# A change to a kernel

A Trainium2 kernel in raw Bass. Each change is traced through the code before it is run; then its result is given, and at the end why.

## The inputs

From the reference program:

~~~python
D_MODEL = 2048
BATCH = 1
SEQ = 256
DEPTH = 2
DEC_BATCH = 8
DEC_SEQ = 1
PAST_LEN = 2048
PAGE_SIZE = 128
RET_HEADS = 8
RET_HEAD_DIM = 128
RET_WIDTH = RET_HEADS * RET_HEAD_DIM
CONV_CH = D_MODEL - RET_WIDTH
MIX_WIDTH = RET_WIDTH + CONV_CH
CONV_K = 31
P_DIM = 256
RET_CHUNK = 128
ROPE_BASE = 10000.0
EPS = 1e-6
IN_COLS = 4 * RET_WIDTH + 3 * CONV_CH
SPLITS = (RET_WIDTH, 2 * RET_WIDTH, 3 * RET_WIDTH, 4 * RET_WIDTH,
          4 * RET_WIDTH + CONV_CH, 4 * RET_WIDTH + 2 * CONV_CH)
kernel_name = "hymba_retention_conformer_step"
_drawn_inputs = setup_inputs
def setup_inputs(seed: int = 0) -> dict:
    key = jax.random.key(seed)
    ks = jax.random.split(key, 24)
    f32 = jnp.float32
    nrm = lambda k, shape, s: jax.random.normal(k, shape, f32) * s
    gain = lambda k, shape: 1.0 + 0.02 * jax.random.normal(k, shape, f32)
    return {
        "x_prompt": nrm(ks[0], (BATCH, SEQ, D_MODEL), 1.0),
        "x_sample": nrm(ks[1], (DEC_BATCH, DEC_SEQ, D_MODEL), 1.0),
        "state_ret": nrm(ks[2], (DEPTH, DEC_BATCH, RET_HEADS, RET_HEAD_DIM, RET_HEAD_DIM), 0.05),
        "state_conv": nrm(ks[3], (DEPTH, DEC_BATCH, CONV_K - 1, CONV_CH), 0.5),
        "p_prompt": nrm(ks[4], (DEPTH, BATCH, SEQ, P_DIM), 1.0),
        "p_sample": nrm(ks[5], (DEPTH, DEC_BATCH, DEC_SEQ, P_DIM), 1.0),
        "w_in": nrm(ks[6], (DEPTH, D_MODEL, IN_COLS), D_MODEL ** -0.5),
        "w_out": nrm(ks[7], (DEPTH, MIX_WIDTH, D_MODEL), MIX_WIDTH ** -0.5),
        "g_ret": gain(ks[8], (DEPTH, RET_WIDTH)),
        "w_dw": nrm(ks[9], (DEPTH, CONV_K, CONV_CH), CONV_K ** -0.5),
        "b_dw": nrm(ks[10], (DEPTH, CONV_CH), 0.01),
        "g_cn": gain(ks[11], (DEPTH, CONV_CH)),
        "b_cn": nrm(ks[12], (DEPTH, CONV_CH), 0.01),
        "w_pw2": nrm(ks[13], (DEPTH, CONV_CH, CONV_CH), CONV_CH ** -0.5),
        "b_pw2": nrm(ks[14], (DEPTH, CONV_CH), 0.01),
        "g_pre": gain(ks[15], (DEPTH, D_MODEL)),
        "g_post": gain(ks[16], (DEPTH, D_MODEL)),
        "w_ple": nrm(ks[17], (DEPTH, P_DIM, D_MODEL), P_DIM ** -0.5),
        "g_ple": gain(ks[18], (DEPTH, D_MODEL)),
        "w_ple_gate": nrm(ks[19], (DEPTH, D_MODEL, D_MODEL), D_MODEL ** -0.5),
    }
def setup_inputs(seed=0):
    import zlib
    import numpy as np
    out = dict(_drawn_inputs(seed))
    spreads = {}
    factors = {'g_ret': 52.244,
     'b_dw': 4.937,
     'g_cn': 75.985,
     'b_cn': 151.718,
     'b_pw2': 103.993,
     'g_post': 8.339,
     'g_ple': 13.16}
    for name, (base, spread) in spreads.items():
        noise = np.random.default_rng([zlib.crc32(name.encode()), seed]).standard_normal(out[name].shape)
        drawn = base * np.exp(spread * noise) if base else spread * noise
        out[name] = __import__('jax').numpy.asarray(drawn.astype(out[name].dtype))
    for name, factor in factors.items():
        out[name] = (out[name] * factor).astype(out[name].dtype)
    return out
~~~

## The kernel

This version passes the check below. Parts that the changes do not touch are left out, as marked.

~~~python
import numpy as np
import concourse.bass as bass
from concourse import mybir
from contextlib import ExitStack
import itertools
F32 = mybir.dt.float32
F32R = mybir.dt.float32r
ACT = mybir.ActivationFunctionType
ALU = mybir.AluOpType
AX = mybir.AxisListType
P = 128
DEPTH, D_MODEL, SEQ, DEC, PAST = 2, 2048, 256, 8, 2048
HEADS, CONV, TAPS, P_DIM = 8, 1024, 31, 256
EPS = 1e-6
R = SEQ + DEC
KT = D_MODEL // P
# ... lines 17 to 20 left out
SLAB = KT * P
RING, RAW = 4, 2
T_C, T_H, T_G, T_W, T_O, T_EA, T_M, T_EB, T_T, TILES = 0, 16, 48, 56, 64, 78, 86, 88, 96, 112
S_C, S_H, S_G, S_W, S_O, S_EA, S_M, S_T, SLABS = 0, 16, 48, 56, 60, 74, 75, 77, 93
V_PRE, V_POST, V_PLE, V_RET, V_BDW, V_GCN, V_BCN, V_BPW, V_DW = 0, 16, 32, 48, 56, 64, 72, 80, 88
# ... lines 26 to 30 left out
K_END = K_GAM + HEADS
K_MASK = K_END + HEADS
# ... lines 33 to 35 left out
def constants():
# ... lines 37 to 47 left out
    row = np.arange(P)
    for h in range(HEADS):
        for chunk in range(2):
            c[:, K_KDEC + 2 * h + chunk] = np.exp(-log_g[h] * (row + P * chunk)) * P ** -0.5
            c[:, K_GE + 3 * h + chunk] = EPS * np.exp(-2 * log_g[h] * (row + P * chunk))
        c[:, K_GE + 3 * h + 2] = EPS
        c[:, K_GAM + h] = np.exp(log_g[h])
        c[:, K_END + h] = np.exp(log_g[h] * (SEQ - 1))
    c[:, K_MASK:K_MASK + DEC] = (row[:, None] % DEC) == np.arange(DEC)[None, :]
    return c
OUT_FIRST, PLE_HALF = 14, 8
H_GROUPS = 8
def tile_done_at(l, t):
    return t + (TILES * l + 1)
BANKS = 4
QW = 72
def bank_free_at(l, quad):
    return quad + (TILES // BANKS * l + 1)
def read_out_at(l, quad):
    return quad + (TILES // BANKS * l + 2)
class Signals:
    def __init__(self, nc):
        self.vecs_in = nc.alloc_semaphore("vecs_in")
# ... lines 71 to 74 left out
        self.state_in = nc.alloc_semaphore("state_in")
        self.state_out = nc.alloc_semaphore("state_out")
        self.sprompt_out = nc.alloc_semaphore("sprompt_out")
        self.scp_out = nc.alloc_semaphore("scp_out")
        self.scs_out = nc.alloc_semaphore("scs_out")
        self.y_out = nc.alloc_semaphore("y_out")
        self.hi_ready = nc.alloc_semaphore("hi_ready")
        self.lo_ready = nc.alloc_semaphore("lo_ready")
        self.tile_done = nc.alloc_semaphore("tile_done")
        self.xhi_ready = nc.alloc_semaphore("xhi_ready")
        self.xin_ready = nc.alloc_semaphore("xin_ready")
        self.chi_ready = nc.alloc_semaphore("chi_ready")
        self.c_ready = nc.alloc_semaphore("c_ready")
        self.phi_ready = nc.alloc_semaphore("phi_ready")
        self.pin_ready = nc.alloc_semaphore("pin_ready")
        self.rhi_ready = nc.alloc_semaphore("rhi_ready")
        self.ret_ready = nc.alloc_semaphore("ret_ready")
        self.cohi_ready = nc.alloc_semaphore("cohi_ready")
# ... lines 93 to 125 left out
        self.silu_ready = nc.alloc_semaphore("silu_ready")
# ... lines 127 to 137 left out
        self.sprompt_ready = nc.alloc_semaphore("sprompt_ready")
# ... lines 139 to 153 left out
def build(nc, ctx, x_t, p_t, s_ret, s_conv, vecs_d, consts_d, w_in, w_pw, w_out, w_ple, w_gate,
# ... lines 155 to 157 left out
    def sb(name, shape, dt=F32, at=None):
        size = int(np.prod(shape[1:])) * 4
        where = cursor[0] if at is None else at
        if at is None:
# ... lines 162 to 166 left out
    whi = sb("whi", [P, RING, SLAB], F32R)
    wlo = sb("wlo", [P, RING, SLAB], F32R)
# ... lines 169 to 172 left out
    c_buf = sb("c_buf", [P, CT, R], at=sb_at["b_hi"][0] + CT * R * 4)
    gc_buf = sb("gc_buf", [P, CT, R], at=sb_at["b_lo"][0] + CT * R * 4)
    c_lo = sb("c_lo", [P, CT, R], F32R, at=sb_at["c_buf"][0])
    pb_hi = sb("pb_hi", [P, SLAB], F32R, at=sb_at["c_buf"][0])
    pb_raw = sb("pb_raw", [P, SLAB], at=sb_at["gc_buf"][0])
    pb_lo = sb("pb_lo", [P, SLAB], F32R, at=sb_at["gc_buf"][0])
    e_sq = sb("e_sq", [P, 2, 2, R], at=sb_at["a_lo"][0] + (CT + PT) * R * 4)
    e_sum = sb("e_sum", [P, 2, R], at=sb_at["e_sq"][1])
# ... lines 181 to 194 left out
    m_buf = sb("m_buf", [P, KT, R], at=work)
    e_buf = sb("e_buf", [P, KT, R], at=sb_at["m_buf"][1])
    u_buf = sb("u_buf", [P, CT, UW], at=work)
    ln_sq = sb("ln_sq", [P, CT, R], at=work)
    c_hi = sb("c_hi", [P, CT, R], F32R, at=work)
    ust = sb("ust", [P, CT, TAPS, DEC], at=sb_at["u_buf"][1])
    s_new = sb("s_new", [P, DEC * P], at=sb_at["u_buf"][1])
    heads_at = sb_at["ust"][1]
    sprod = sb("sprod", [P, CT // 2, DEC, TAPS], at=heads_at)
    cursor[0] = heads_at
    vbd = sb("vbd", [P, DEC, P], F32R)
# ... lines 206 to 224 left out
    assert sb_at["sprod"][1] <= sb_at["vbd"][1]
    def sm(name, at, n):
        return small[:, at:at + n]
    st, rs = sm("st", 0, 3), sm("rs", 4, 3)
    rx3, r2 = sm("rx3", 8, 3), sm("r2", 12, 2)
    kk = small[:, 16:32].rearrange("p (h c) -> p h c", c=2)
    eg = small[:, 32:56].rearrange("p (h c) -> p h c", c=3)
    rs8 = small[:, 80:96].rearrange("p (a b) -> p a b", a=2)
    bn = sm("bn", 96, 18)
    mv = small[:, 116:122].rearrange("p (c s) -> p c s", s=2)
    var_t, sc_t, nb_t, minus_mean = (small[:, 124 + 4 * i:127 + 4 * i] for i in range(4))
    minus_half = sm("minus_half", 140, 3)
    held = sm("held", 156, 1)
    accum_all = nc.alloc_psum_tensor("accum_all", [P, BANKS, 512], F32)
    ps = [nc.alloc_psum_tensor(f"ps{i}", [P, 512], F32) for i in range(BANKS, 8)]
    accum = [accum_all[:, b, :] for b in range(BANKS)]
    ps_tr, ps_po, ps_s0, ps_s1 = ps
    ident = cst[:, K_ID:K_ID + P]
    tri = cst[:, K_TRI:K_TRI + P]
    s = Signals(nc)
    raw_in = [nc.alloc_semaphore("raw_even_in"), nc.alloc_semaphore("raw_odd_in")]
    acc_free = [nc.alloc_semaphore(f"acc_{b}_free") for b in range(BANKS)]
# ... lines 247 to 255 left out
    def vec(l, at, n=1):
        return vecs[:, l, bass.ds(at, n)]
    def wide(ap, shape):
        return ap.unsqueeze(1).to_broadcast(shape)
    def rows(t, tile, n=1):
        return t[:, :, :].rearrange("p k r -> p (k r)")[:, bass.ds(tile * R, n * R)]
    block = ctx.enter_context(nc.Block())
    @block.sync
    def _(sp):
        def load(l, slab, j, src, first_row, first=False):
            if not first:
                sp.wait_ge(s.lo_ready, slab + (SLABS * l - 1))
            side = (SLABS * l + j) % RAW
            sp.dma_start(raw[:, side, :], src[bass.ds(first_row, P), :]).then_inc(raw_in[side], 16)
        def load_x(g):
            sp.dma_start(x[:, 4 * g:4 * g + 4, :], x_t[:, 4 * g:4 * g + 4, :]).then_inc(s.x_in[g], 16)
        for l in range(DEPTH):
            in_row = 56 * l
            for j in range(4):
                for g in {(0, 0): (0,), (0, 1): (1, 2, 3)}.get((l, j), ()):
                    load_x(g)
                load(l, S_C + j, j, w_in, P * (in_row + (40, 32)[j % 2] + j // 2), first=l == 0 and j < RAW)
            with sp.Fori(1, 4) as i:
                for j in range(4):
                    load(l, 4 * i + (S_C + j), j, w_in, P * (2 * i + (in_row + (40, 32)[j % 2] + j // 2)))
            with sp.Fori(0, HEADS) as h:
                for j in range(4):
                    load(l, 4 * h + (S_H + j), j, w_in, P * (h + (in_row + HEADS * j)))
            with sp.Fori(0, 2) as i:
                for j in range(4):
                    load(l, 4 * i + (S_G + j), j, w_in, P * (4 * i + (in_row + 48 + j)))
            for j in range(4):
                load(l, S_W + j, j, w_pw, P * (4 * l + j))
            with sp.Fori(0, 3) as i:
# ... lines 290 to 296 left out
            with sp.Fori(0, 4) as i:
# ... lines 298 to 300 left out
            sp.wait_ge(s.xnew, KT * (DEPTH - 1) + 4 * i + 4)
            sp.dma_start(y_t[:, 4 * i:4 * i + 4, :], x[:, 4 * i:4 * i + 4, :]).then_inc(s.y_out, 16)
        sp.wait_ge(s.state_out, 16 * HEADS * DEPTH)
        sp.wait_ge(s.sprompt_out, 16 * HEADS * DEPTH + 1)
        sp.wait_ge(s.scp_out, 16 * DEPTH)
        sp.wait_ge(s.scs_out, 16 * DEPTH)
        sp.wait_ge(s.y_out, 16 * 4)
    @block.tensor
    def _(pe):
        def gemm(l, quad, bank, slab, j, at, k_tiles, operands, k_wait=None, among={}, fresh=True, weights=None):
            slot = (SLABS * l + j) % RING
            w_hi, w_lo = weights or (whi[:, slot, :], wlo[:, slot, :])
            pe.wait_ge(acc_free[bank], bank_free_at(l, quad))
            if fresh:
                pe.wait_ge(s.lo_ready, slab + (SLABS * l + 1))
            for k in range(k_tiles):
                if k_wait:
                    k_wait(k)
                if k in among:
                    among[k]()
                w = at + P * k
                hi, lo = operands(k)
                pe.matmul(accum[bank][:, 0:R], w_hi[:, w:w + P], hi, start=k == 0, stop=False)
                pe.matmul(accum[bank][:, 0:R], w_hi[:, w:w + P], lo, start=False, stop=False)
                mm = pe.matmul(accum[bank][:, 0:R], w_lo[:, w:w + P], hi, start=False, stop=k == k_tiles - 1)
            mm.then_inc(s.tile_done, 1)
        in_a = lambda k: (a_hi[:, k, :], a_lo[:, k, :])
        in_b = lambda k: (b_hi[:, k, :], b_lo[:, k, :])
        in_c = lambda k: (c_hi[:, k, :], c_lo[:, k, :])
        mixed = lambda k: in_b(k) if k < HEADS else in_a(k - HEADS)
        in_p = lambda k: in_a(CT + k)
        def stat_sum(l, k, *bufs):
            bank = stat_bank(k)
            for c, r in enumerate((0, P, R - P)):
                for n, buf in enumerate(bufs):
                    mm = pe.matmul(bank[:, c:c + 1], buf[:, r:r + P], ones[:, 0:1], start=n == 0,
                                   stop=n == len(bufs) - 1)
            mm.then_inc(s.sum_done, 1)
        def stat_bcast(l, k):
            pe.wait_ge(s.stat_rs, stat_at(l, k))
            bank = stat_bank(k)
            column = lambda c: rs[:, c:c + 1].to_broadcast([P, P])
            pe.matmul(bank[:, 0:P], column(0), ident, start=True, stop=True)
            pe.matmul(bank[:, P:2 * P], column(1), ident, start=True, stop=True)
            pe.matmul(bank[:, 2 * P:R], column(2), cst[:, K_ID + P - DEC:K_ID + P], start=True,
# ... lines 346 to 359 left out
        def ret_values(l, h):
# ... lines 361 to 370 left out
            blocks = vbd[:, :, :].rearrange("p b v -> p (b v)")
# ... lines 372 to 374 left out
        def ret_samples(l, h):
            pe.wait_ge(s.snew_ready, h + (HEADS * l + 1))
            for b in range(DEC):
                mm = pe.matmul(ps_s1[0:QW, 0:P], q_diag[:, b, :], s_new[:, b * P:(b + 1) * P], start=b == 0,
# ... lines 379 to 385 left out
        def three_tiles(l, tile, slab, operands, k_wait, behind):
            step = KT // H_GROUPS
            for g, t in itertools.product(range(H_GROUPS), range(3)):
                slot = (SLABS * l + slab + t) % RING
                if g == 0:
                    pe.wait_ge(acc_free[t], bank_free_at(l, tile // BANKS))
                    pe.wait_ge(s.lo_ready, slab + (SLABS * l + t + 1))
                if t == 0:
                    k_wait(g)
                for k in range(step * g, step * g + step):
                    w, out = slice(P * k, P * k + P), accum[t][:, 0:R]
                    hi, lo = operands(k)
                    pe.matmul(out, whi[:, slot, w], hi, start=k == 0, stop=False)
                    pe.matmul(out, whi[:, slot, w], lo, start=False, stop=False)
                    mm = pe.matmul(out, wlo[:, slot, w], hi, start=False, stop=k == KT - 1)
                if g == H_GROUPS - 1:
                    mm.then_inc(s.tile_done, 1)
                if t == 2 and g in behind:
                    behind[g]()
        def head(l, h, prev, turn):
            for j in range(4):
                gemm(l, h + T_H // BANKS, j, 4 * h + (S_H + j), j, 0, KT, in_a)
                if turn and j == 0:
                    ret_turn(l, h - 2)
                if prev and j < 3:
                    (ret_scores, ret_values, ret_samples)[j](l, h - 1)
        def sum_x():
            if l:
                pe.wait_ge(s.xsq_used, KT * l)
                stat_sum(l, ST_X, acc[3 * l % 2])
            else:
                pe.wait_ge(s.sq0_added, 4)
                stat_sum(l, ST_X, *(e_buf[:, k, :] for k in range(4)))
        for l in range(DEPTH):
            if l == 0:
                pe.wait_ge(s.consts_set, 1)
            for j in range(4):
                gemm(l, 0, j, S_C + j, j, 0, KT, in_a,
                     k_wait=(lambda k: pe.wait_ge(s.xin_ready, KT * l + k + 1)) if j == 0 else None,
                     among={1: {4 if l else 13: sum_x}, 2: {2 if l else 8: lambda: stat_bcast(l, ST_X)}}.get(j, {}))
            with pe.Fori(1, 4) as i:
                for j in range(4):
                    gemm(l, i, j, 4 * i + (S_C + j), j, 0, KT, in_a)
            pe.wait_ge(s.consts_in, 16)
            head(l, 0, False, False)
            head(l, 1, True, False)
            with pe.Fori(2, HEADS) as h:
                head(l, h, True, True)
            def mean_over_channels():
                pe.wait_ge(s.ln_summed, 2 * l + 1)
                pe.wait_ge(s.p_ready, HEADS * (l + 1))
                pe.matmul(ps_po[:, 0:R], ones_mean[:, :], acc[(3 * l + 1) % 2][:, :], start=True,
# ... lines 438 to 441 left out
                stat_sum(l, ST_LN, acc[3 * l % 2])
            def last_values():
                pe.wait_ge(s.ln_centered, l + 1)
                ret_values(l, 7)
            among = {1: {12: mean_over_channels}, 2: {2: last_values},
                     3: {2: lambda: ret_samples(l, 7), 8: variance_sum},
                     4: {9: lambda: stat_bcast(l, ST_LN), 14: lambda: ret_turn(l, 7)}}
            for t in range(CT):
                gemm(l, (T_G + t) // BANKS, t % BANKS, S_G + t, t % 4, 0, KT, in_a, among=among.get(t, {}))
                if t == 0:
                    ret_turn(l, 6)
                    ret_scores(l, 7)
            for j in range(4):
                for e in range(2):
                    gemm(l, (T_W + 2 * j) // BANKS, (2 * j + e) % BANKS, S_W + j, j, e * CT * P, CT, in_c, fresh=e == 0,
                         k_wait=(lambda k: pe.wait_ge(s.c_ready,
                                                      3 * l + (1, 1, 2, 2, 3, 3, 3,
                                                              3)[k])) if j == 0 and e == 0 else None)
            pe.wait_ge(s.ln_scaled, 2 * l + 2)
            for j in range(4):
                gemm(l, T_O // BANKS, j, S_O + j, j, 0, KT, mixed,
                     k_wait=(lambda k: pe.wait_ge(s.ret_ready, HEADS * l + k + 2) if k < HEADS
                             else pe.wait_ge(s.cout_ready, CT * l + k - HEADS + 1)) if j == 0 else None)
            with pe.Fori(1, 3) as i:
                for j in range(4):
                    gemm(l, i + T_O // BANKS, j, 4 * i + (S_O + j), j, 0, KT, mixed)
            def out_tile(n, tile):
                gemm(l, tile // BANKS, tile % BANKS, S_O + tile - T_O if n < OUT_FIRST else S_M + n - OUT_FIRST,
# ... lines 470 to 473 left out
            for e in range(PLE_HALF):
                gemm(l, (T_EA + e) // BANKS, (T_EA + e) % BANKS, S_EA, S_EA, e * PT * P, PT, in_p, fresh=e == 0)
# ... lines 476 to 478 left out
            for e in range(PLE_HALF):
                gemm(l, (T_EB + e) // BANKS, (T_EB + e) % BANKS, 0, 0, e * PT * P, PT, in_p, fresh=False,
                     weights=(pb_hi, pb_lo))
# ... lines 482 to 493 left out
            gemm(l, T_T // BANKS, 3, S_T + 3, S_T + 3, 0, KT, in_b)
            with pe.Fori(1, 4) as i:
                for j in range(4):
                    gemm(l, i + T_T // BANKS, j, 4 * i + (S_T + j), S_T + j, 0, KT, in_b)
            pe.wait_ge(s.bcast_read, spread_at(l, ST_E))
    @block.scalar
    def _(act):
        def next_hi(l, body, j, tile):
            slot, side = (SLABS * l + j) % RING, (SLABS * l + j) % RAW
            act.wait_ge(raw_in[side], body * 32 + 16 * ((SLABS * l + j + 4) // RAW + 1))
            act.wait_ge(s.tile_done, tile_done_at(l, tile))
            nc.scalar.activation(whi[:, slot, :], raw[:, side, :], ACT.Copy).then_inc(s.hi_ready, 1)
        def conv_in(l, i):
            for j in range(4):
                ct = 2 * i + j // 2
                if j % 2 == 0:
                    next_hi(l, i, j, 4 * i + j)
                    act.wait_ge(acc_free[j], read_out_at(l, i))
                    nc.scalar.activation(tmp[2][:, :], tmp[0][:, :], ACT.Tanh, scale=0.5).then_inc(s.tanh_ready, 1)
                else:
                    next_hi(l, i, j, 4 * i + j)
                    act.wait_ge(s.u_ready, ct + (CT * l + 1))
                    ust_flat = ust[:, :, :, :].rearrange("p c k b -> p (c k b)")
                    nc.scalar.activation(ust_flat[:, bass.ds(ct * (TAPS * DEC) + PAD * DEC, DEC)],
                                         u_flat[:, bass.ds(ct * UW + PAD + SEQ,
                                                           DEC)], ACT.Copy).then_inc(s.ust_ready, 1)
        def ret_rows(l, h):
            kcol = lambda chunk: small[:, bass.ds((h - 1) * 2 + (16 + chunk), 1)]
            act.wait_ge(s.scores_done, h + HEADS * l)
            nc.scalar.activation(vrow[:, :], ps_tr[:, 0:2 * P], ACT.Copy)
            nc.scalar.activation(krow[:, 0:P], ps_tr[:, 2 * P:3 * P], ACT.Copy, scale=kcol(0))
            nc.scalar.activation(krow[:, P:2 * P], ps_tr[:, 3 * P:4 * P], ACT.Copy, scale=kcol(1))
            nc.scalar.activation(stack[0:32, :], ps_s1[0:32, 0:P], ACT.Copy).then_inc(s.rows_ready, 1)
            for b in range(DEC):
                block_of_b = nc.scalar.activation(vbd[0:32, b, :], ps_s1[0:32, P:2 * P], ACT.Copy,
                                                  scale=cst[0:32, K_MASK + b:K_MASK + b + 1])
            block_of_b.then_inc(s.vbd_ready, 1)
        def ret_prompt_state(l, h):
# ... lines 532 to 534 left out
            nc.scalar.activation(s_prompt[:, :], ps_tr[:, 0:P], ACT.Copy,
                                 scale=cst[:, bass.ds((h - 1) + K_END, 1)]).then_inc(s.sprompt_ready, 1)
            act.wait_ge(s.sprompt_ready, n)
            act.dma_start(sp_out[bass.ds(n * P - P, P), :], s_prompt[:, :]).then_inc(s.sprompt_out, 16)
        def gate_silu(l, h):
            n = h + HEADS * l
            act.wait_ge(acc_free[3], read_out_at(l, h + (T_H // BANKS - 1)))
            act.wait_ge(s.rt_ready, n)
            nc.scalar.activation(sg[:, :], gz[:, :], ACT.Silu).then_inc(s.sg_ready, 1)
        def head(l, h, prev, turn):
# ... lines 545 to 547 left out
            act.wait_ge(s.tile_done, tile_done_at(l, 4 * h + T_H))
            if prev or l:
                act.wait_ge(s.rope_done, n)
            nc.scalar.activation(zs[:, 0, :], accum[0][:, 0:R], ACT.Copy)
            nc.scalar.activation(zw[0:64, 0, :], accum[0][64:P, 0:R], ACT.Copy)
            nc.scalar.activation(zw[64:P, 0, :], accum[0][0:64, 0:R], ACT.Copy).then_inc(acc_free[0], 1)
            if prev:
                ret_rows(l, h)
            next_hi(l, 4 + h, 0, 4 * h + T_H)
            act.wait_ge(s.tile_done, tile_done_at(l, 4 * h + (T_H + 1)))
            nc.scalar.activation(zs[:, 1, :], accum[1][:, 0:R], ACT.Copy)
            nc.scalar.activation(zw[0:64, 1, :], accum[1][64:P, 0:R], ACT.Copy)
            nc.scalar.activation(zw[64:P, 1, :], accum[1][0:64, 0:R], ACT.Copy).then_inc(acc_free[1], 1)
# ... lines 561 to 566 left out
            next_hi(l, 4 + h, 1, 4 * h + (T_H + 1))
            act.wait_ge(s.tile_done, tile_done_at(l, 4 * h + (T_H + 2)))
            nc.scalar.activation(vt[:, :], accum[2][:, 0:R], ACT.Copy).then_inc(acc_free[2], 1)
            if prev:
                ret_samples_out(l, h)
            act.wait_ge(s.kv_ready, n + 1)
            nc.scalar.activation(stack_cols[:, 0, 0:2, :], wide(ks[:, :], [P, 2, DEC]), ACT.Copy)
            nc.scalar.activation(stack_cols[:, 1, 0:4:2, :], wide(vs[:, :], [P, 2, DEC]),
                                 ACT.Copy).then_inc(s.stack_hi_ready, 1)
            next_hi(l, 4 + h, 2, 4 * h + (T_H + 2))
            next_hi(l, 4 + h, 3, 4 * h + (T_H + 3))
            if prev:
                state_in(l, h)
        def state_in(l, h):
            n = h + HEADS * l
            act.wait_ge(s.sample_out_done, n)
            act.wait_ge(s.state_out, 16 * n)
            act.dma_start(s_new[:, :], s_ret[bass.ds(n * P, P), :]).then_inc(s.state_in, 16)
        def ret_samples_out(l, h):
            n = h + HEADS * l
            act.wait_ge(s.snew_ready, n)
            act.dma_start(ss_out[bass.ds(n * P - P, P), :], s_new[:, :]).then_inc(s.state_out, 16)
        def ret_normalise(l, h):
            act.wait_ge(s.ret_rs, h + HEADS * l)
            for chunk in range(2):
                nc.scalar.activation(og[:, chunk, :], ps_po[:, chunk * P:(chunk + 1) * P], ACT.Identity,
                                     bias=nb_t[:, chunk:chunk + 1], scale=sc_t[:, chunk:chunk + 1])
            nc.scalar.activation(og[0:DEC, 2, :], ps_s1[0:DEC, 0:P], ACT.Identity,
                                 bias=nb_t[0:DEC, 2:3], scale=sc_t[0:DEC, 2:3]).then_inc(s.og_ready, 1)
        def ret_round(l, h):
            act.wait_ge(s.rt_ready, h + (HEADS * l + 1))
            nc.scalar.activation(rows(b_hi, h - 1), rt[:, :], ACT.Copy).then_inc(s.rhi_ready, 1)
        def channel_silu(l, c):
            act.wait_ge(s.ln_scaled, 2 * l + 1 + c // 4)
            nc.scalar.activation(c_buf[:, c, :], c_buf[:, c, :], ACT.Silu, bias=vec(l, V_BCN + c),
                                 scale=vec(l, V_GCN + c)).then_inc(s.silu_ready, 1)
# ... lines 603 to 605 left out
        def first_hi(j):
            act.wait_ge(raw_in[j % RAW], 16 * (j // RAW + 1))
            nc.scalar.activation(whi[:, j, :], raw[:, j % RAW, :], ACT.Copy).then_inc(s.hi_ready, 1)
        act.wait_ge(s.vecs_in, 16)
        for g in range(4):
            act.wait_ge(s.x_in[g], 16)
            for k in range(4 * g, 4 * g + 4):
                nc.scalar.activation(a_hi[:, k, :], x[:, k, :], ACT.Copy,
                                     scale=vec(0, V_PRE + k)).then_inc(s.xhi_ready, 1)
# ... lines 615 to 622 left out
        for l in range(DEPTH):
# ... lines 624 to 630 left out
            with act.Fori(0, 4) as i:
# ... lines 632 to 643 left out
            act.dma_start(s_new[:, :], s_ret[HEADS * l * P:(HEADS * l + 1) * P, :]).then_inc(s.state_in, 16)
            act.wait_ge(s.zeros_set, l + 1)
            head(l, 1, True, False)
            with act.Fori(2, HEADS) as h:
                head(l, h, True, True)
            for t in range(CT):
# ... lines 650 to 661 left out
                act.wait_ge(acc_free[t % BANKS], read_out_at(l, (T_G + t) // BANKS))
# ... lines 663 to 670 left out
                next_hi(l, 12 + t // 4, t % 4, T_G + t)
                for part, c0, c1 in {4: ((0, 0, 2), (1, 2, 4)), 5: ((2, 4, 8),)}.get(t, ()):
# ... lines 673 to 675 left out
                    nc.scalar.activation(c_hi[:, c0:c1, :], c_buf[:, c0:c1, :], ACT.Copy).then_inc(s.chi_ready, 1)
            act.wait_ge(s.tile_done, tile_done_at(l, T_W - 1))
            act.wait_ge(s.p_in, 16 * (l + 1))
            nc.scalar.activation(a_hi[:, CT:CT + PT, :], p_in[:, :, :], ACT.Copy).then_inc(s.phi_ready, 1)
            for j in range(4):
                for e in range(2):
                    act.wait_ge(acc_free[(2 * j + e) % BANKS], read_out_at(l, (T_W + 2 * j) // BANKS))
                    nc.scalar.activation(a_hi[:, 2 * j + e, :], gc_buf[:, 2 * j + e, :],
                                         ACT.Copy).then_inc(s.cohi_ready, 1)
                next_hi(l, 14, j, T_W + 2 * j + 1)
            act.wait_ge(s.state_out, 16 * HEADS * (l + 1))
# ... lines 687 to 689 left out
            def m_out(n, tile, bank):
                act.wait_ge(s.tile_done, tile_done_at(l, tile))
                act.wait_ge(s.msq_used, out_squares_used(l, n - 1))
                nc.scalar.activation(sq[:, bank % 2, :], accum[bank][:, 0:R], ACT.Square).then_inc(s.msq_ready, 1)
                nc.scalar.activation(rows(m_buf, n), accum[bank][:, 0:R], ACT.Copy,
                                     scale=vec(l, n + V_POST)).then_inc(acc_free[bank], 1)
            def e_out(pair):
                tile = T_EA + 2 * pair if 2 * pair < PLE_HALF else T_EB + 2 * pair - PLE_HALF
                bank = tile % BANKS
# ... lines 699 to 701 left out
                both = accum_all[:, bank:bank + 2, 0:R]
                nc.scalar.activation(e_sq[:, pair % 2, :, :], both, ACT.Square).then_inc(acc_free[bank + 1], 1)
                nc.scalar.activation(e_buf[:, 2 * pair:2 * pair + 2, :], both, ACT.Copy).then_inc(acc_free[bank], 1)
            def h_hi(g):
# ... lines 706 to 708 left out
                nc.scalar.activation(b_hi[:, 2 * g:2 * g + 2, :], x[:, 2 * g:2 * g + 2, :],
                                     ACT.Copy).then_inc(s.hhi_ready, 1)
            with act.Fori(0, 3) as i:
# ... lines 712 to 715 left out
            nc.scalar.activation(pb_hi[:, :], pb_raw[:, :], ACT.Copy).then_inc(s.pbhi_ready, 1)
# ... lines 717 to 737 left out
            def gate_tanh(i, j):
# ... lines 739 to 742 left out
                nc.scalar.activation(tmp[j % 2][:, :], accum[j][:, 0:R], ACT.Tanh, scale=0.5).then_inc(acc_free[j], 1)
            def next_x(t, side):
# ... lines 745 to 747 left out
                nc.scalar.activation(rows(a_hi, t), rows(x, t), ACT.Copy,
                                     scale=vec(l + 1, t + V_PRE)).then_inc(s.xhi_ready, 1)
# ... lines 750 to 757 left out
            with act.Fori(1, 3) as i:
# ... lines 759 to 774 left out
    @block.vector
    def _(dve):
        v = nc.vector
        dw = lambda l, at: vecs[:, l, bass.ds(at + V_DW, 1)]
        def lo(l, body, j):
            slot, side = (SLABS * l + j) % RING, (SLABS * l + j) % RAW
            dve.wait_ge(s.hi_ready, body * 4 + (SLABS * l + j + 1))
            v.tensor_tensor(wlo[:, slot, :], raw[:, side, :], whi[:, slot, :].bitcast(F32),
                            ALU.subtract).then_inc(s.lo_ready, 1)
        def x_lo(l, t):
            dve.wait_ge(s.xhi_ready, t + (KT * l + 1))
            v.scalar_tensor_tensor(rows(a_lo, t), rows(x, t), vec(l, t + V_PRE), rows(a_hi, t).bitcast(F32),
                                   ALU.mult, ALU.subtract).then_inc(s.xin_ready, 1)
        def stat_scale(l, k, width):
            dve.wait_ge(s.sum_done, stat_at(l, k))
            v.tensor_scalar(st, stat_bank(k)[:, 0:3], 1.0 / width, EPS, ALU.mult, ALU.add).then_inc(s.stat_scaled, 1)
        def stat_read(l, k, dst, by=1.0):
            dve.wait_ge(s.bcast_done, stat_at(l, k))
            bank = stat_bank(k)
            v.tensor_scalar(dst[:, :], bank[:, 0:R], by, None, ALU.mult).then_inc(s.bcast_read, 1)
        def factors(l):
            at = 5 * l
# ... lines 797 to 801 left out
            dve.wait_ge(s.rfac_step, at + 4)
# ... lines 803 to 815 left out
        def conv_u(l, i, j):
# ... lines 817 to 819 left out
            v.scalar_tensor_tensor(u_flat[:, bass.ds(ct * UW + PAD, R)], tmp[2][:, :], 1.0, tmp[1][:, :], ALU.add,
                                   ALU.mult).then_inc(s.u_ready, 1)
        def taps(l, done, ct, k0, k1, first, last):
            done = done + TAPS_DONE * l
            even = c_flat[:, bass.ds(ct * R, SEQ)]
            odd = tmp[3][:, 0:SEQ]
            for m in range(first, last):
                src = u_flat[:, bass.ds(ct * UW + (k0 + m), SEQ)]
                w = dw(l, ct * TAPS + (k0 + m))
                if m == 0 and k0 == 0:
                    dve.wait_ge(s.u_ready, ct + (CT * l + 1))
                    v.tensor_scalar(even, src, w, vec(l, ct + V_BDW), ALU.mult, ALU.add).then_inc(s.tap_done, 1)
                elif m == 0:
                    dve.wait_ge(s.tap_done, done)
                    v.scalar_tensor_tensor(even, src, w, even, ALU.mult, ALU.add).then_inc(s.tap_done, 1)
# ... lines 835 to 837 left out
                else:
                    out = odd if m % 2 else even
                    dve.wait_ge(s.tap_done, done + (m - 1))
                    v.scalar_tensor_tensor(out, src, w, out, ALU.mult, ALU.add).then_inc(s.tap_done, 1)
            if last == k1 - k0:
                dve.wait_ge(s.tap_done, done + (k1 - k0))
                v.tensor_tensor(even, even, odd, ALU.add).then_inc(s.tap_done, 1)
# ... lines 845 to 855 left out
        def sample_sums(l, half):
            dve.wait_ge(s.sconv_step, 5 * l + 2 * half + 1)
            n = CT // 2 * DEC
            v.tensor_reduce(r_t[:, half * n:half * n + n], sprod[:, :, :, :].rearrange("p c b k -> p (c b) k"), AX.X,
                            ALU.add).then_inc(s.sconv_step, 1)
            if half:
                dve.wait_ge(s.sconv_step, 5 * l + 4)
                bias = vecs[:, l, V_BDW:V_BDW + CT].unsqueeze(2).to_broadcast([P, CT, DEC])
                v.tensor_tensor(c_buf[:, :, SEQ:R], r_t[:, 0:CT * DEC].rearrange("p (c b) -> p c b", c=CT), bias,
                                ALU.add).then_inc(s.sconv_step, 1)
        def ret_scores(l, h):
            dve.wait_ge(s.scores_done, h + HEADS * l)
            kcol = lambda chunk: small[:, bass.ds((h - 1) * 2 + (16 + chunk), 1)]
# ... lines 869 to 872 left out
        def ret_state(l, h):
            n = h + HEADS * l
            gamma = cst[:, bass.ds((h - 1) + K_GAM, 1)]
            dve.wait_ge(s.values_done, n)
            dve.wait_ge(s.state_in, 16 * n)
            v.scalar_tensor_tensor(s_new[:, 0:4 * P], s_new[:, 0:4 * P], gamma, ps_s0[:, :], ALU.mult, ALU.add)
            v.scalar_tensor_tensor(s_new[:, 4 * P:8 * P], s_new[:, 4 * P:8 * P], gamma, ps_s1[:, :], ALU.mult,
                                   ALU.add).then_inc(s.snew_ready, 1)
            v.bn_stats(bn[:, 0:6], ps_po[:, 0:P])
            v.bn_stats(bn[:, 6:12], ps_po[:, P:2 * P]).then_inc(s.bn_done, 1)
        def ret_stats(l, h):
# ... lines 884 to 892 left out
            v.tensor_tensor(var_t, mv[:, :, 1], small[:, bass.ds((h - 1) * 3 + 32, 3)], ALU.add)
# ... lines 894 to 905 left out
        def head(l, h, prev, turn, beside):
            n = h + HEADS * l
            body = 5 + h
# ... lines 909 to 913 left out
            lo(l, body, 0)
            dve.wait_ge(acc_free[1], read_out_at(l, h + T_H // BANKS))
# ... lines 916 to 922 left out
            v.tensor_tensor(qk[:, :, :], zs[:, :, :], zw[:, :, :], ALU.add).then_inc(s.rope_done, 1)
# ... lines 924 to 926 left out
            lo(l, body, 1)
            dve.wait_ge(acc_free[2], read_out_at(l, h + T_H // BANKS))
# ... lines 929 to 939 left out
            v.tensor_tensor(stack_cols[:, 1, 1:4:2, :], wide(vs[:, :], [P, 2, DEC]),
                            stack_cols[:, 1, 0:4:2, :].bitcast(F32), ALU.subtract).then_inc(s.stack_in, 1)
            if prev:
                ret_stats(l, h)
            beside[3]()
            lo(l, body, 2)
            dve.wait_ge(s.tile_done, tile_done_at(l, 4 * h + (T_H + 3)))
            dve.wait_ge(s.sg_ready, n + 1)
            v.tensor_tensor(gz[:, :], accum[3][:, 0:R], r_x[:, :], ALU.mult).then_inc(acc_free[3], 1)
            lo(l, body, 3)
        def parts(l, segments):
            one_by_one = [(seg, m) for seg in segments for m in range(seg[3] - seg[2])]
            count = len(one_by_one)
            def run(j):
                for seg, m in one_by_one[count * j // 4:count * (j + 1) // 4]:
                    taps(l, *seg, m, m + 1)
            return [lambda j=j: run(j) for j in range(4)]
        u_flat = u_buf[:, :, :].rearrange("p c r -> p (c r)")
# ... lines 958 to 975 left out
        for g in range(4):
            for k in range(4 * g, 4 * g + 4):
                x_lo(0, k)
            if g == 0:
                lo(0, 0, 0)
        lo(0, 0, 1)
        for g in range(1, 4):
            dve.wait_ge(s.sq0_ready, g + 1)
            dve.wait_ge(s.sq0_added, g)
            v.tensor_tensor(e_buf[:, 0:4, :], e_buf[:, 0:4, :], e_buf[:, 4 * g:4 * g + 4, :],
                            ALU.add).then_inc(s.sq0_added, 1)
        lo(0, 0, 2)
        dve.wait_ge(s.consts_in, 16)
        for l in range(DEPTH):
# ... lines 990 to 993 left out
            lo(l, 0, 3)
            lo(l, 1, 0)
# ... lines 996 to 998 left out
            conv_a(l, 0, 1)
            lo(l, 1, 1)
            factors(l)
            conv_u(l, 0, 1)
            conv_b(l, 0, 2)
            taps(l, 0, 0, 0, CONV_0, 0, CONV_0 // 2)
            lo(l, 1, 2)
            conv_a(l, 0, 3)
            lo(l, 1, 3)
            conv_u(l, 0, 3)
            taps(l, 0, 0, 0, CONV_0, CONV_0 // 2, CONV_0)
            seen = CONV_C + 1
            with dve.Fori(1, 4) as i:
                beside = parts(l, [((i - 1) * seen + (CONV_0 + 1), i, 0, CONV_C)])
                for j in range(4):
                    (conv_b, conv_a)[j % 2](l, i, j)
                    beside[j]()
                    lo(l, 1 + i, j)
                    if j % 2:
                        conv_u(l, i, j)
            at = [CONV_0 + 1 + 3 * seen]
            def segment(ct, k0, k1):
                at[0] += k1 - k0 + 1
                return (at[0] - (k1 - k0 + 1), ct, k0, k1)
            conv_0 = parts(l, [segment(0, CONV_0, CONV_H0)])
            samples = (lambda: sample_products(l, 0), lambda: sample_sums(l, 0),
                       lambda: sample_products(l, 1), lambda: sample_sums(l, 1))
# ... lines 1026 to 1028 left out
            start, stride = at[0], TAPS + CONV_2 + 3
            with dve.Fori(0, 2) as i:
# ... lines 1031 to 1034 left out
            at[0] += 2 * stride
            head(l, 6, True, True, parts(l, [segment(3, CONV_C, TAPS), segment(6, CONV_2, CONV_3)]))
            head(l, 7, True, True, parts(l, [segment(6, CONV_3, TAPS), segment(7, CONV_2, TAPS)]))
            assert at[0] == TAPS_DONE
            def channel_sum(src, dst):
                v.tensor_reduce(dst[:, :], src[:, :, :].rearrange("p c r -> p r c"), AX.X,
                                ALU.add).then_inc(s.ln_summed, 1)
            def gate_in(t):
                dve.wait_ge(s.tile_done, tile_done_at(l, T_G + t))
                if t >= 2:
                    dve.wait_ge(s.gc_ready, CT * l + t)
                v.tensor_tensor(tmp[t % 2][:, :], accum[t % BANKS][:, 0:R], r_x[:, :],
                                ALU.mult).then_inc(acc_free[t % BANKS], 1)
# ... lines 1048 to 1056 left out
            lo(l, 13, 0)
# ... lines 1058 to 1062 left out
            lo(l, 13, 1)
            gate_in(2)
            stat_scale(l, ST_LN, CONV)
            lo(l, 13, 2)
            ret_stats(l, 8)
            gate_in(3)
            lo(l, 13, 3)
# ... lines 1070 to 1079 left out
            lo(l, 14, 0)
            gate_in(5)
            lo(l, 14, 1)
# ... lines 1083 to 1087 left out
            lo(l, 14, 2)
            gate_in(7)
            dve.wait_ge(s.gc_ready, CT * (l + 1) + 1)
            for j in range(4):
                for e in range(2):
                    c = 2 * j + e
                    dve.wait_ge(s.tile_done, tile_done_at(l, T_W + c))
                    v.scalar_tensor_tensor(gc_buf[:, c, :], accum[c % BANKS][:, 0:R], vec(l, V_BPW + c),
                                           gc_buf[:, c, :], ALU.add, ALU.mult).then_inc(acc_free[c % BANKS], 1)
                    if e == 0 and j:
                        lo(l, 15, j - 1)
                if j == 0:
                    lo(l, 14, 3)
# ... lines 1101 to 1108 left out
            lo(l, 15, 3)
            with dve.Fori(0, 3) as i:
                for j in range(4):
                    lo(l, 16 + i, j)
# ... lines 1113 to 1115 left out
            for j in range(4):
                lo(l, 19, j)
# ... lines 1118 to 1124 left out
            def add_m(g):
                dve.wait_ge(s.h_step, 2 * H_GROUPS * l + 2 * g + 1)
                v.tensor_tensor(group(x, g), group(x, g), group(m_buf, g), ALU.add).then_inc(s.h_step, 1)
# ... lines 1128 to 1131 left out
            for g in range(H_GROUPS):
                if g == H_GROUPS - 1:
                    dve.wait_ge(acc_free[(T_M + 1) % BANKS], read_out_at(l, (T_M + 1) // BANKS))
# ... lines 1135 to 1139 left out
            lo(l, 20, 0)
            def gate_mul(t, i, j):
                side = j % 2
                dve.wait_ge(acc_free[j], read_out_at(l, i + T_T // BANKS))
                v.scalar_tensor_tensor(tmp[2 + side][:, :], tmp[side][:, :], 1.0, rows(e_buf, t), ALU.add,
                                       ALU.mult).then_inc(s.gate_step, 1)
            def gate_add(t, side):
                dve.wait_ge(s.gate_step, t + (KT * l + 1))
                v.scalar_tensor_tensor(rows(x, t), tmp[2 + side][:, :], vec(l, t + V_PLE), rows(x, t), ALU.mult,
                                       ALU.add).then_inc(s.xnew, 1)
            def gate_tiles(i, last_body=False):
# ... lines 1151 to 1153 left out
                for j in range(4):
# ... lines 1155 to 1159 left out
                    if not last_body or (j < 2 and not last):
                        lo(l, i + (20 + (j + 1) // 4), (j + 1) % 4)
# ... lines 1162 to 1165 left out
            with dve.Fori(1, 3) as i:
                gate_tiles(i)
            gate_tiles(3, last_body=True)
            if not last:
                x_lo(l + 1, KT - 1)
                lo(l + 1, 0, 2)
    @block.gpsimd
    def _(pool):
        def add(buf, square, first, used):
            if first:
                nc.gpsimd.tensor_copy(buf, square).then_inc(used, 1)
            else:
                nc.gpsimd.tensor_tensor(buf, buf, square, ALU.add).then_inc(used, 1)
        def add_out(l, n):
            pool.wait_ge(s.msq_ready, KT * l + n + 1)
            pool.wait_ge(s.msq_used, out_squares_used(l, n))
            add(acc[(3 * l + 1) % 2][:, :], sq[:, n % 2, :], n == 0, s.msq_used)
        def add_ple(l, pair):
            tile = T_EA + 2 * pair if 2 * pair < PLE_HALF else T_EB + 2 * pair - PLE_HALF
            pool.wait_ge(acc_free[tile % BANKS + 1], read_out_at(l, tile // BANKS))
            if pair:
                pool.wait_ge(s.esq_used, PLE_HALF * l + pair)
            add(e_sum[:, :, :], e_sq[:, pair % 2, :, :], pair == 0, s.esq_used)
        def add_x(l, n):
# ... lines 1190 to 1192 left out
            add(acc[(3 * l + 1) % 2][:, :], sq[:, n % 2, :], n == 0, s.xsq_used)
        def root(l, k):
            pool.wait_ge(s.stat_scaled, stat_at(l, k))
            nc.gpsimd.tensor_tensor(rs, st, minus_half, ALU.pow).then_inc(s.stat_rs, 1)
        def ret_root(l, h):
            n = h + HEADS * l
            pool.wait_ge(s.stat_ready, n + 1)
            nc.gpsimd.tensor_tensor(sc_t, var_t, minus_half, ALU.pow).then_inc(s.pool_step, 1)
            pool.wait_ge(s.pool_step, n + 1)
            nc.gpsimd.tensor_tensor(nb_t, minus_mean, sc_t, ALU.mult).then_inc(s.ret_rs, 1)
# ... lines 1203 to 1208 stand in the diff
            with pool.Fori(0, HEADS - 1) as h:
                ret_root(l, h)
            root(l, ST_LN)
            ret_root(l, HEADS - 1)
            pool.wait_ge(s.mean_done, l + 1)
            pool.wait_ge(s.sum_done, stat_at(l, ST_LN))
            for n in range(OUT_FIRST):
                add_out(l, n)
            for pair in range(4):
                add_ple(l, pair)
# ... lines 1219 to 1226 left out
def kernel(x_prompt, x_sample, state_ret, state_conv, p_prompt, p_sample, w_in, w_out, g_ret, w_dw,
# ... lines 1228 to 1239 left out
    a = {k: np.asarray(w) for k, w in dict(
        x_prompt=x_prompt, x_sample=x_sample, state_ret=state_ret, state_conv=state_conv, p_prompt=p_prompt,
        p_sample=p_sample, w_in=w_in, w_out=w_out, g_ret=g_ret, w_dw=w_dw, b_dw=b_dw, g_cn=g_cn, b_cn=b_cn,
# ... lines 1243 to 1249 left out
    ins = {
# ... lines 1251 to 1256 left out
        "w_in": slabs(a["w_in"], KT, 1),
# ... lines 1258 to 1282 left out
~~~

## The check

Each version is built for the chip and then run in the instruction-level simulator with its race detector on. The run must end, and the outputs must be finite and agree with the reference within bounds. A version can fail by a data race, a semaphore race, a deadlock, NaN or inf, wrong values, a read of memory that it has not written, or a refusal by the build. The simulator fills memory that was never written with NaN and refuses most reads of bytes that still belong to an earlier tile.

## Change 1, to the kernel above

~~~diff
--- before.py
+++ after.py
@@ -1203,6 +1203,7 @@
         for l in range(DEPTH):
             root(l, ST_X)
             pool.wait_ge(s.sconv_step, 5 * (l + 1))
+            nc.gpsimd.dma_start(vbd[:, :, :].rearrange("p a b -> p (a b)"), s_new[:, :], accum_op=ALU.add).then_inc(s.state_out, 0 + 16)
             nc.gpsimd.memset(vbd[:, :, :].bitcast(F32), 0.0)
             nc.gpsimd.memset(stack[:, :].bitcast(F32), 0.0)
             nc.gpsimd.memset(og[:, 2, :], 0.0).then_inc(s.zeros_set, 1)
~~~

### Trace

1. The diff has one hunk, in the `pool` program, once per layer. After `pool.wait_ge(s.sconv_step, 5 * (l + 1))` it adds a DMA on the gpsimd queue. The source is `s_new[:, :]` (F32, [128, 1024]) and the destination is `vbd` flattened to [128, 1024] (F32R), with `accum_op=ALU.add` and +16 on `s.state_out`. The `memset` of `vbd`, the two further memsets and `zeros_set` follow unchanged.

2. Shapes and engine. `vbd` is [P, DEC, P] = 8*128 = 1024 elements and `s_new` is DEC*P = 1024, so the counts agree. Both tensors are in SBUF, and the operation accumulates from F32 into F32R. The Trainium skill's DMA page ties both accumulate and cast to the GpSimd queue, which is the issuer here. It does not say whether the two combine. No printed line shows a refusal.

3. Which bytes are these? `s_new` is placed `at=sb_at["u_buf"][1]`, the same start as `ust`. `ust` holds 8*31*8 = 1984 words, so the DMA's 1024 source words are the first part of `ust` at this point. `vbd` is first allocated after `cursor[0] = heads_at`, where `sprod` also starts. `sprod` is 4*8*31 = 992 words, against 1024 for `vbd`.

4. Is the source written, and is the accumulate's read of the destination covered? The wait at l=0 is `sconv_step >= 5`, which `sample_sums(l, 1)` reaches with its last increment, so the products in `sprod` are finished. Words 0 to 991 of `vbd` therefore hold products. Words 992 to 1023 have no printed writer before the first memset in layer 0. An accumulate reads its destination, so by the printed lines it may meet unwritten bytes there. The lines that fill the rest of `ust` are left out. This is a second possible fault, and it lies inside the same DMA.

5. Does anything order the DMA before the next instruction? The next line is `nc.gpsimd.memset(vbd[:, :, :].bitcast(F32), 0.0)`. Between the two there is no `wait_ge`. The DMA's only completion signal is `s.state_out`, and the pool program shows no wait on it near here. A DMA on the Pool queue is only issued in queue order. Its descriptors are run by the SDMA engines, and by the Trainium skill's DMA page the data has landed only when the full 16 has arrived. The same page says an accumulate reads its destination and writes it later, with nothing holding the bytes in between. So the memset writes words 0 to 1023 on 128 partitions while the DMA may be reading or writing the same 4096 bytes per partition. The two accesses overlap fully and are unordered, at l=0 and again at l=1.

6. Could a later wait cover it? `zeros_set` is raised by the memset of `og`, not by the DMA. ScalarE waits on `zeros_set >= l + 1` before `head(l, 1, True, False)`, and `ret_rows` then writes `vbd[0:32, b, :]`. That write has no direct wait on the DMA either.

7. Source side. ScalarE issues `act.dma_start(s_new[:, :], s_ret[...])` before its `zeros_set` wait. The waits just before it are left out, but the new DMA's completion is carried only by `state_out`. In layer 0 no printed earlier wait on `state_out` is needed for that load. The load of `s_new` can therefore land while the new DMA is reading those words, which is a second unordered pair.

8. Semaphore counts. `state_out` used to get 16 per head from `ret_samples_out`. `state_in(0, 1)` waits for `16 * n` = 16, meaning store 1 is complete. Now the pool's DMA can supply that 16 while store 1 is still reading `s_new`, and the load for head 1 may overwrite it. In the middle, at n=4, 64 can be met with store 4 unfinished. At the last wait of layer 1, 256 can be met out of 288. This is a wait that different increments can meet. It does not hang, because the counts only run high.

9. Ranking. The memset directly behind the DMA on the same queue is the first conflicting access, it occurs in the first layer, and it is unordered on every schedule. The `s_new` overlap and the ambiguous `state_out` wait come later, in the head phase. The 32 words without a printed writer concern values that the memset is meant to overwrite, so NaN or a refused read is a weaker candidate. The forecast is failure by a data race on `vbd` between the accumulating DMA and the memset.

Verdict before the run: it fails with a data race (chance of passing: 2 in 100).

### Result

The version read memory that it had not written, or went out of bounds.

~~~text
RuntimeError: Attempt to read data for sbuf tensor s_new_86 (id: 43) accessed memory that's potentially conflicting with
  - ust_85 (line 165, 
~~~

## Trying a fix

The message, cut after "(line 165, ", refuses a read of `s_new_86` (id 43) because the bytes conflict with `ust_85`; the 165 belongs to `ust_85`. Both tensors start at `sb_at["u_buf"][1]`. The added `dma_start` waits only for `sconv_step`, when `ust` has been used but nothing orders ScalarE's load of `s_new`. Its accumulate would likewise read `vbd` while `sprod` still holds those bytes. A repair must wait for load `HEADS * l + 1`, zero `vbd` before the accumulate, and wait for the accumulate before the clearing `memset`. Step 8's borrowed `state_out` count needs its own semaphore. Waiting in the pool program before `zeros_set` serves because ScalarE issues the load before it waits there, and head 1 overwrites `s_new` later.

~~~diff
--- before.py
+++ after.py
@@ -79,4 +79,6 @@
         self.scs_out = nc.alloc_semaphore("scs_out")
         self.y_out = nc.alloc_semaphore("y_out")
+        self.vbd_cleared = nc.alloc_semaphore("vbd_cleared")
+        self.vbd_added = nc.alloc_semaphore("vbd_added")
         self.hi_ready = nc.alloc_semaphore("hi_ready")
         self.lo_ready = nc.alloc_semaphore("lo_ready")
@@ -1204,5 +1206,10 @@
             root(l, ST_X)
             pool.wait_ge(s.sconv_step, 5 * (l + 1))
-            nc.gpsimd.dma_start(vbd[:, :, :].rearrange("p a b -> p (a b)"), s_new[:, :], accum_op=ALU.add).then_inc(s.state_out, 0 + 16)
+            nc.gpsimd.memset(vbd[:, :, :].bitcast(F32), 0.0).then_inc(s.vbd_cleared, 1)
+            pool.wait_ge(s.vbd_cleared, l + 1)
+            pool.wait_ge(s.state_in, 16 * (HEADS * l + 1))
+            nc.gpsimd.dma_start(vbd[:, :, :].rearrange("p a b -> p (a b)").bitcast(F32), s_new[:, :],
+                                accum_op=ALU.add).then_inc(s.vbd_added, 16)
+            pool.wait_ge(s.vbd_added, 16 * (l + 1))
             nc.gpsimd.memset(vbd[:, :, :].bitcast(F32), 0.0)
             nc.gpsimd.memset(stack[:, :].bitcast(F32), 0.0)
~~~

The source is read after its load and the destination after its clearing, while the final `memset` and `zeros_set` follow completion. Layer totals of eight loads give waits of 16 and 144 on `state_in`. `state_out` regains its old counts. The F32 view avoids a cast. The remaining risk is a left-out wait that makes ScalarE's load depend on `zeros_set`, which would deadlock, or a left-out DVE ordering that lets `s_new` change early. Both look unlikely. Chance of passing: 86 in 100.

The patched version passed the check.

The patched version passed the check, and was not run on a chip. The patch cures the refused read and keeps the accumulating DMA, whose sum the last `memset` still discards. It gives up adding onto what `sprod` left, and `zeros_set` now waits for a load and for the DMA. The wait on `state_in`, the zeroing of `vbd`, the F32 view and the separate semaphore went in together, so no run proves any of them alone.

## Why change 1 failed

The check's description gives the deciding rule: it "refuses most reads of bytes that still belong to an earlier tile". For most reads, having been written is not enough; the write must be under the name that is read. Before the change the pool program only overwrote `vbd` here. In the printed lines `s_new` is first read in `ret_state`, behind `dve.wait_ge(s.state_in, 16 * n)`.

On a chip the stale read alone would be harmless if the memset surely came last. By the Trainium skill's DMA page only the full completion count shows that data has landed, and the memset waits for none. Sums with `ust` data can therefore land in `vbd` after the zeroing; this was not run.

The trace in hindsight. Step 3 had the deciding fact, "the first part of `ust` at this point", and drew nothing from it. Step 4 opened with "Is the source written" but of the source it said only that the lines filling the rest of `ust` are left out, and it counted only the destination's words. It was assumed that readable bytes at that address suffice. Asking who writes under the name `s_new` before `sconv_step` reaches 5 gives no ordered writer in the printed lines of layer 0.

Step 9 then ranked the memset as the "first conflicting access", although the DMA's own source read is met first. It also called a refused read "a weaker candidate" by weighing only the 32 tail words of `vbd`. Step 4 had passed words 0 to 991 because they hold products, but those were written under the name `sprod`.

The unordered pair on `vbd` in step 5 and the surplus on `state_out` in step 8 (288 against 256) follow from the code, but no run shows them. The patched version has neither: the last memset waits for the DMA, and the DMA counts on a semaphore of its own.

To carry over. When an added instruction reads a buffer placed with `at=` over another, find the write made under that buffer's own name that is ordered before the read, with no write under an overlapping name in between. The destination of an accumulating DMA is read too, so it needs the same check. Settle this before ranking races.
